# A change to a kernel

A Trainium2 kernel in raw Bass. Each change is traced through the code before it is run; then its result is given, and at the end why.

## The inputs

From the reference program:

~~~python
D_MODEL = 2048
BATCH = 1
SEQ = 256
DEPTH = 1
EPS = 1e-6
NSA_HEAD_DIM = 128
NSA_HEADS = D_MODEL // 256
NSA_KV_GROUPS = 2
NSA_HPG = NSA_HEADS // NSA_KV_GROUPS
NSA_WIDTH = NSA_HEADS * NSA_HEAD_DIM
NSA_KV_WIDTH = NSA_KV_GROUPS * NSA_HEAD_DIM
CMP_BLOCK = 32
CMP_STRIDE = 16
SLC_BLOCK = 64
SLC_TOPK = 16
WINDOW = 512
Q_BLOCK = 128
SEL_BIG = 1e6
RWKV_HEAD_DIM = 64
RWKV_HEADS = D_MODEL // 128
RWKV_WIDTH = RWKV_HEADS * RWKV_HEAD_DIM
W_RANK = 64
A_RANK = 64
G_RANK = 160
LNX_EPS = 64e-5
NSA_COLS = NSA_WIDTH + 6 * NSA_KV_WIDTH + 3 * NSA_HEADS
RWKV_COLS = 3 * RWKV_WIDTH + W_RANK + A_RANK + G_RANK
IN_COLS = NSA_COLS + RWKV_COLS
MIX_WIDTH = NSA_WIDTH + RWKV_WIDTH
MEM_TOKENS = 256
MEM_HEADS = 4
MEM_HEAD_DIM = D_MODEL // MEM_HEADS
N_GROUPS = 4
EXPERTS_PER_GROUP = 8
N_EXPERTS = N_GROUPS * EXPERTS_PER_GROUP
TOP_K_INNER = 2
EXPERT_FF = 256
kernel_name = "hymba_nsa_rwkv7_hiermoe_layer"
~~~

The reference program's inputs, by name, type and shape:

~~~text
x: float32 [1, 256, 2048]
mem: float32 [1, 256, 2048]
ln1_g: float32 [1, 2048]
w_in: float32 [1, 2048, 5944]
cmp_pos_k: float32 [1, 32, 128]
cmp_w1_k: float32 [1, 4096, 128]
cmp_w2_k: float32 [1, 128, 128]
cmp_pos_v: float32 [1, 32, 128]
cmp_w1_v: float32 [1, 4096, 128]
cmp_w2_v: float32 [1, 128, 128]
nsa_norm_g: float32 [1, 1024]
rwkv_mu: float32 [1, 3360]
rwkv_w0: float32 [1, 1024]
rwkv_w_up: float32 [1, 64, 1024]
rwkv_a0: float32 [1, 1024]
rwkv_a_up: float32 [1, 64, 1024]
rwkv_g_up: float32 [1, 160, 1024]
rwkv_k_k: float32 [1, 1024]
rwkv_k_a: float32 [1, 1024]
rwkv_r_k: float32 [1, 16, 64]
rwkv_lnx_g: float32 [1, 1024]
rwkv_lnx_b: float32 [1, 1024]
w_out: float32 [1, 2048, 2048]
ln_mem_g: float32 [1, 2048]
ln2_g: float32 [1, 2048]
wq_mem: float32 [1, 2048, 2048]
wk_mem: float32 [1, 2048, 2048]
wv_mem: float32 [1, 2048, 2048]
wo_mem: float32 [1, 2048, 2048]
ln3_g: float32 [1, 2048]
router_group_w: float32 [1, 2048, 4]
router_group_b: float32 [1, 4]
router_expert_w: float32 [1, 2048, 32]
router_expert_b: float32 [1, 32]
moe_w_gate: float32 [1, 32, 2048, 256]
moe_w_up: float32 [1, 32, 2048, 256]
moe_w_down: float32 [1, 32, 256, 2048]
lnf_g: float32 [2048]
~~~

## The kernel

This version passes the check below. Parts that the changes do not touch are left out, as marked.

~~~python
from contextlib import ExitStack
import concourse.bass as bass
from concourse import mybir
F32 = mybir.dt.float32
F32R = mybir.dt.float32r
I32 = mybir.dt.int32
ALU = mybir.AluOpType
ACT = mybir.ActivationFunctionType
AX = mybir.AxisListType
P = 128
T, D = 256, 2048
NT = T // P
NC = D // P
EPS = 1e-6
HD = 128
NH, NG = 8, 2
# ... lines 17 to 23 left out
SIDES = (tuple(zip(HEADS, HEADS)), tuple(zip(HEADS, HEADS[::-1])))
# ... lines 25 to 39 left out
class Progress:
    def __init__(self, sem, steps):
        self.sem, self.steps, self.n = sem, list(steps), 0
        self.value = {k: i + 1 for i, k in enumerate(self.steps)}
        assert len(self.value) == len(self.steps)
    def at(self, key):
        return self.sem, self.value[key]
    def mark(self, key):
        assert self.steps[self.n] == key, (self.steps[self.n], key)
        self.n += 1
        return self.sem, 1
def decoder_layer(nc, x_in, mem, ln1_g, w_in, cmp_pos_k, cmp_w1_k, cmp_w2_k, cmp_pos_v, cmp_w1_v,
# ... lines 52 to 56 left out
    with ctx:
        def sem(name):
            return ctx.enter_context(nc.semaphore(name))
# ... lines 60 to 64 left out
        def over(name, at, *dims, dtype=F32R):
            return nc.alloc_sbuf_tensor_at(name, [P, *dims], dtype, offset=arena_base + 4 * at)
# ... lines 67 to 87 left out
        hT_at = fixed.at
        hT = fixed.take(NC, T)
        concat_at = fixed.at
# ... lines 91 to 104 left out
        x_slot = over("tokens", start, NT, D, dtype=F32)
        r1 = Region(start, ARENA)
        qT = r1.take(NH, T)
        kvc = r1.take(4, T)
# ... lines 109 to 128 left out
        first_square_junk = over("first_square_junk", -(-r1.at // 8) * 8, NT, D, dtype=mybir.dt.bfloat16)
# ... lines 130 to 143 left out
        HI = 47744
        assert r1.at <= HI
        piece_at = [2 * UN, 2 * UN + 2 * PW, 3 * UN, 3 * UN + 2 * PW, HI + 8 * T, HI - 2 * PW - 384]
        blk = over("compress_blocks", piece_at[-1], 2, CMP, 32, dtype=F32)
        r1.at = piece_at[4] + 2 * PW
# ... lines 149 to 151 left out
        zer = over("zeros", r1.at, P)[:, :]
        r1.take(P)
        diag_at = r1.at
        dg = over("norm_diagonals", diag_at, NT, P, dtype=F32)
# ... lines 156 to 158 left out
        kmT = r2.take(NC, T)
        vm = r2.take(NT, D)
        keep2 = r2.at
        biasw = r2.take(2, T)
        hc = r2.take(2, 32)
        hc2 = r2.take(2, 32)
        hc3 = r2.take(2, 32)
        w2 = r2.take(2, P)
        kcmp = r2.take(32)
        vcmp = r2.take(2, P)
        sm_at = r2.at
        sm = r2.take(2, 2 * T + 16)
        pr = r2.take(2, 2 * T + 16)
        pT = r2.take(2, 5, P)
        ya = r2.take(NT, NH * HD)
        w1_home = (kmT.rearrange("p c t -> p (c t)"), over("compress_v_weights", sm_at, UN, dtype=F32)[:, :])
        assert sm_at + UN <= r2.at
        mxs = r2.take(2, 4)
        sums = r2.take(2, 4)
        coef = r2.take(2, 4)
# ... lines 179 to 184 stand in the diff
        rwkv_hi = over("rwkv_outputs_hi", start, NC // 2, T)
        square_junk = over("square_junk", start + NC // 2 * T, NT, D, dtype=mybir.dt.bfloat16)
        assert start + NC * T <= nsa_end
        x = r3.take(NT, D)
        x_end = r3.at
        mp = r3.take(2, 2, T)
        mpT = r3.take(2, 2, T)
        mst = r3.take(2, 2, 8)
        query_factor, query_minus = r3.take(2), r3.take(2)
        oT = concatT
        qmT = over("memory_queries", start, NC, T, dtype=F32)
        HU = UN // 2
        entries_end = start + NC * 2 * T
        assert entries_end + NT * 2 * T <= keep2 - UN
        units_at = (keep2 - UN, 0, UN, 2 * UN, 3 * UN, concat_at, ARENA - UN, hT_at)
        expert_unit = [over(f"expert_unit{i}", at, UN, dtype=F32)[:, :] for i, at in enumerate(units_at)]
        h3 = over("h3_by_chunk", start, NC, 2, NT, P)
        hs = over("entries_by_expert", start, NC, 2 * T, dtype=F32)
        r5 = Region(x_end, ARENA - UN)
        lnp, rb = r5.take(NC), r5.take(36)
        hs_pair = over("pair_entries", -(-r5.at // 8) * 8, NC, P, dtype=F32)
# ... lines 206 to 211 left out
        r5.at = -(-r5.at // 8) * 8
        def take_over(name, *dims):
            v = over(name, r5.at, *dims)
            r5.take(*dims)
            return v
        late_square_junk = over("late_square_junk", entries_end, 2, NT, 512, dtype=mybir.dt.bfloat16)
# ... lines 218 to 220 left out
        tTs = over("hidden_turned", entries_end + 2 * NT * P, 2, 2, P, dtype=F32)
        G = over("slot_onehots", r5.at, NT, 4 * CAP, dtype=F32)
        r5.take(NT, 4 * CAP)
        Gt = over("scatter_onehots", entries_end, 2, NT, P)
        G_all = over("entry_onehots", entries_end, NT, 2 * T)
# ... lines 226 to 243 left out
        lspl = [over(f"loop_split{i}", at, 2, HU) for i, at in
                enumerate((2 * UN, 3 * UN, ARENA - 2 * UN, ARENA - UN))]
        over_hT, over_concat = over("act_over_hT", hT_at, NC, T), over("act_over_concat", concat_at, NC, T)
        lnf = expert_unit[unit_of(NPAIR - 1, 0, 0) % NSLOT][:, 0:D]
        final_junk = over("final_square_junk", units_at[unit_of(NPAIR - 1, 0, 0) % NSLOT] + D, 8, 512,
# ... lines 249 to 275 left out
        bank = [banks[:, i, :] for i in range(8)]
# ... lines 277 to 293 left out
        nsa_order = [[("q", 0)], [("q", 1)], [], [("kc", 0), ("vc", 0), ("q", 2), ("q", 3), ("ks", 0), ("kw", 0),
                                                  ("vs", 0), ("vw", 0)]]
        nsa_col = {("q", i): 256 * i for i in range(4)}
        nsa_col.update({("kc", 0): 1024, ("vc", 0): 1280, ("ks", 0): 1536, ("vs", 0): 1792,
                        ("kw", 0): 2048, ("vw", 0): 2304})
        FIRST = len(units)
        for g in range(NGRP):
            if g + 1 < NGRP:
                rkv(g + 1)
            for key in nsa_order[g]:
                units.append((key, win, nsa_col[key]))
        NW = len(units)
        wkm = wk_mem[0].rearrange("(c p) n -> p c n", p=P)
        wvm = wv_mem[0].rearrange("(c p) n -> p c n", p=P)
        mem_units = [("mk", i) for i in range(8)] + [("mv", i) for i in range(8)]
        for w, i in mem_units:
            units.append(((w, i), wkm if w == "mk" else wvm, i * UC))
        NU = len(units)
        PIECES = 4 * NU
        WPIECES = 4 * NW
        MPIECES = PIECES - WPIECES
        keys = [k for k, _, _ in units]
        index = {k: n for n, k in enumerate(keys)}
# ... lines 317 to 321 left out
        piece_hi, piece_lo, piece_read = sem("piece_hi"), sem("piece_lo"), sem("piece_read")
        s_first = sem("first_unit_low_chunks_loaded")
        s_prm, s_ln1 = sem("params_loaded"), sem("first_gain_loaded")
        s_up = sem("up_loaded")
        s_gates = sem("gate_weights_loaded")
        s_mem = [sem(f"mem_tile{tt}_loaded") for tt in range(NT)]
        s_w2 = sem("w2_loaded")
        s_x = sem("x_loaded")
        x_tile = [sem(f"x_tile{tt}_loaded") for tt in range(NT)]
        s_w1 = [sem(f"compress_weights{i}_loaded") for i in range(2)]
        s_late = sem("late_params_loaded")
        s_out = sem("out_stored")
        dve_self, act_self, pool_self = sem("dve_self"), sem("act_self"), sem("pool_self")
        class Chain:
            def __init__(self, eng, s):
                self.eng, self.s, self.n = eng, s, 0
            def __call__(self, ins):
                self.n += 1
# ... lines 340 to 346 stand in the diff
        act_c = Progress(sem("act_params"), ["tm"])
        LV = range(1, 6)
        FLIPPED = ((0, 1), (0, 2), (1, 2), (0, 1), (0, 1))
        def away(lv, c):
            return sum(c in chunks for chunks in FLIPPED[:lv - 1]) % 2
        def inverse_at(lv, c, pi):
            return 4 * (pi ^ away(lv, c)) + c if lv else 2 * c + pi
        def turned_inverse_at(lv, c, pi):
            if lv == 0:
                return 2 * c + pi
            same = c in FLIPPED[lv - 1]
            return 4 * same + 2 * sum((d in FLIPPED[lv - 1]) == same for d in range(c)) + pi
        def level_banks(lv):
            return [2 + 2 * ((lv - 1 + i) % 3) for i in range(3)]
        TURNED = (lambda g: ("trb", g, 0), lambda g: ("trb", g, 1), lambda g: ("trv", g), lambda g: ("Z0", g))
        pe_rw = Progress(sem("pe_rwkv"), [
# ... lines 363 to 369 left out
        act_rw = Progress(sem("act_rwkv"), [
# ... lines 371 to 374 left out
        dve_rw = Progress(sem("dve_rwkv"), [
# ... lines 376 to 382 left out
        pool_rw = Progress(sem("pool_rwkv"), [
# ... lines 384 to 390 left out
        act_n = Progress(sem("act_norm"), [k for n in NORMS + ("nf",) for k in ([("n1", q, tt) for tt in range(NT) for q in ("sq", "sqrt")]
                                               if n == "n1" else ([] if n in SUMMED else [(n, "sq")]) + [(n, "sqrt")])])
        dve_n = Progress(sem("dve_norm"), [k for n in NORMS for k in
# ... lines 394 to 400 left out
        act_h1 = Progress(sem("tokens_hi"), range(8))
        act_mh = Progress(sem("mem_hi"), range(8))
        dve_ml = Progress(sem("mem_lo"), range(8))
        pe_n = Progress(sem("pe_norm"), [(n, f) for n in NORMS for f in range(fills[n])])
        HT = [(h, tt) for h in range(NH) for tt in range(NT)]
        NHT = len(HT)
        pe_a = Progress(sem("pe_nsa"), ["h", "sum", "kv"] + [
# ... lines 408 to 410 left out
        dve_a = Progress(sem("dve_nsa"), ["cube", "gelu", "kcmp"] + [
            k for i in range(NHT) for k in (("m", i), ("p", i))])
        act_a = Progress(sem("act_nsa"), ["hcw", "hc", "th"] + [
# ... lines 414 to 416 left out
        pool_a = Progress(sem("pool_nsa"), ["blk"])
# ... lines 418 to 425 left out
        def loop_source(wv_, n, i, s):
            if n == 1:
                return wv_[:, :, bass.ds((2 * i + s) * UC, UC)]
            k = NC // 2 * (s ^ (n == 0))
            return wv_[:, k:k + NC // 2, bass.ds((2 * i) * UC, WC)]
# ... lines 431 to 434 left out
        pe_m = Progress(sem("pe_mem"), [k for w, h in MEM_ORDER
                                        for k in ([(w, h, 0), (w, h, 1)] if w == "s" else [(w, h)])])
        dve_m = Progress(sem("dve_mem"), [k for h in range(MH) for k in
                                          [("m", h, 0), ("m", h, 1), ("p", h, 0), ("p", h, 1)]])
        act_m = Progress(sem("act_mem"), [k for w, h in MEM_ORDER
# ... lines 440 to 446 left out
        pe_r = Progress(sem("pe_router"), ["flat", "logits", "pos", "cnt"])
        dve_r = Progress(sem("dve_router"), ["flat", "h3lo", "goh", "chosen", "routed", "gd", "all0", "all", "base", "posm", "m2", "ovi", "weights"])
        act_r = Progress(sem("act_router"), [("h3hi", i) for i in range(NLU // 2)] + ["flat", "ge", "e2"])
# ... lines 450 to 474 left out
        def part(f):
# ... lines 476 to 479 left out
        GAPS.append(32 * NW - sum(GAPS))
        def raw_unit(n):
            if keys[n] == "misc2":
                return slot(n % 2)[:, 0:NC * 56].rearrange("p (c n) -> p c n", n=56)
            return unit_kc(n % 2)
        def raw_piece(p):
            n, i = divmod(p, 4)
            if keys[n] == "misc2" or keys[n][0] in TOKMAJOR:
                return raw_unit(n)[:, 4 * i:4 * i + 4, :]
            return raw_unit(n)[:, 8 * (i % 2):8 * (i % 2) + 8, i // 2 * P:i // 2 * P + P]
        def piece_buffer(p):
            m = p - WPIECES
            if m < NPW:
                return pieces[p % NPW]
            return pieces[NPW if m % NPB == NPW else (WPIECES + m % NPB) % NPW]
        def piece_earlier(p):
            return p - (NPW if p < WPIECES + NPW else NPB)
        def piece_turn(p):
            return {1: 1, 3: 2}[p] if p < 4 else p - 1
        def read_turn(p):
            return {1: 3, 2: 2}.get(p, p + 1)
        def piece_half(p, part):
            n = p // 4
            if keys[n] == "misc2":
                return piece_buffer(p)[:, part, 0:4 * 56].rearrange("p (c n) -> p c n", n=56)
            return piece_buffer(p)[:, part, :].rearrange("p (c n) -> p c n", n=UC if keys[n][0] in TOKMAJOR else P)
# ... lines 506 to 517 left out
        def h3_part(part, tt, i):
            return h3[:, :, part, tt, P // PAIRS * i:P // PAIRS * (i + 1)]
# ... lines 520 to 527 left out
        def _(sp):
            def load(n):
                key, src, c0 = units[n]
                if n >= 2:
                    sp.wait_ge(piece_lo, 4 * (n - 2) + 2)
                    if n == 2:
                        sp.wait_ge(*pool_c.at(("first", 2)))
                if key == "misc2":
# ... lines 536 to 544 left out
            for half, landed in enumerate((s_first, raw_full[0])):
# ... lines 546 to 572 left out
            for n in range(2, NW):
# ... lines 574 to 579 left out
            load(NW)
            for i, (w) in enumerate((cmp_w1_k, cmp_w1_v)):
                sp.dma_start(w1_home[i].rearrange("p (l f) -> p l f", l=CMP),
                             w[0].rearrange("(l d) f -> d l f", d=HD)).then_inc(s_w1[i], 16)
            for i, w in enumerate((cmp_w2_k, cmp_w2_v)):
                sp.dma_start(w2[:, i, :], w[0]).then_inc(s_w2, 16)
            for n in range(NW + 1, NU):
                load(n)
            def load_unit(expert, kind, i, full):
                if kind < 2:
                    for gu, src in enumerate((moe_w_gate, moe_w_up)):
                        w = src[0, bass.ds(expert, 1)].rearrange("e (p c) n -> p (e c) n", p=P)
                        sp.dma_start(gate_up_unit(i)[:, gu], w[:, kind * (NC // 2):kind * (NC // 2) + NC // 2, :])\
                            .then_inc(full, 16)
                else:
                    w = moe_w_down[0, bass.ds(expert, 1)].rearrange("e (c p) n -> p (e c) n", p=P)
# ... lines 596 to 600 left out
            for n, (_, w) in enumerate(LOOPS):
                wv_ = w.rearrange("(c p) n -> p c n", p=P)
                if n == 0:
                    for s in range(2):
                        sp.wait_ge(piece_lo, 4 * (NU - 2 + s) + 2)
# ... lines 606 to 700 left out
            with sp.If(nov > 0):
                with sp.Fori(0, ROUNDS - 1) as r:
                    with sp.Fori(0, NPAIR) as j:
                        v = r * NPAIR + j
                        sp.wait_ge(over_done, v + 1)
                        for kind in range(3):
                            for e in range(2):
                                load_unit(j * 2 + e, kind, 2 * kind + e + 1, over_full)
            for f in range(8):
                tt, q = divmod(f, 4)
                cs = slice(q * (D // 4), q * (D // 4) + D // 4)
                sp.wait_ge(*dve_n.at(("nf", "out", f)))
                sp.dma_start(out[0, tt * P:tt * P + P, cs], x[:, tt, cs]).then_inc(s_out, 16)
            sp.wait_ge(s_out, 128)
        @block.tensor
        def _(pe):
# ... lines 717 to 732 stand in the diff
                if key == "misc2":
                    c = 4 * (r // 8) + r % 8
                    if r % 8 >= 4:
                        return
                    for t, (x_, w_) in enumerate(PASSES):
                        mm = pe.matmul(b[0:56, 0:T], w(w_)[:, c % 4, :], hidden_x(x_, c),
                                       start=c + t == 0, stop=c == NC - 1 and t == 2)
                    if r % 8 == 3:
                        mm.then_inc(piece_read, 1)
                    return
                if key[0] in TOKMAJOR:
                    if r == 0:
                        pe.matmul(b2(n % 2, 4), zer, bc(zer.unsqueeze(1), 4, P), start=True, stop=False)
                    half = k % 8 // 4
                    c = 4 * (p % 4) + k % 4
                    for x_, w_ in PASSES:
                        mm = pe.matmul(b[:, half * UC:half * UC + UC], hidden_x(x_, c)[:, half * P:half * P + P],
                                       w(w_)[:, k % 4, :], start=False, stop=r == 2 * NC - 1 and x_ == 1)
                else:
                    half, c = divmod(r, NC)
                    for t, (x_, w_) in enumerate(PASSES):
                        mm = pe.matmul(b[:, half * T:half * T + T], w(w_)[:, k % 8, :], hidden_x(x_, c),
                                       start=c + t == 0 and n > 0, stop=c == NC - 1 and t == 2 and n + half > 0)
                if k % 8 == 7:
                    mm.then_inc(piece_read, 1)
            def pieces_of(p):
                return lambda part: piece_half(p, part)
            filling = Filling(GAPS, 0, 32 * NW)
# ... lines 761 to 763 left out
            def norm_transpose(name, f, src, by, free, place=part):
# ... lines 765 to 773 left out
            def token_transpose(name, f, added, free):
                tt, c4 = part(f)
                pe.wait_ge(out_loop, added + f + 3)
# ... lines 777 to 790 left out
            def first_products(c0, passes):
                for c in range(c0, c0 + 4):
                    for x_, w_ in passes:
                        mm = pe.matmul(bank[0][:, 0:T], piece_half(0, w_)[:, c, :], hidden_x(x_, c), start=False, stop=False)
# ... lines 795 to 800 left out
            first_products(0, PASSES[0:2])
            first_transpose(6)
            pe.wait_ge(*act_h1.at(3))
            first_products(4, PASSES[0:2])
            first_transpose(7)
            first_products(0, PASSES[2:])
            first_products(4, PASSES[2:]).then_inc(piece_read, 1)
# ... lines 808 to 816 left out
            for n in range(FIRST):
                if n:
                    gap()
                if n == FIRST - 2:
                    pe.wait_ge(*act_proj.at("misc2"))
# ... lines 822 to 838 left out
            for g in range(NGRP):
# ... lines 840 to 885 left out
                def turned(lv, b):
                    for n in range(4):
                        for pi in range(2):
                            for r, o in SIDES[pi]:
                                if lv < 3:
                                    l, rr = BK[r, n % 2, pi, chunk(2 * lv - 2 + n // 2)], ident[r, r]
                                elif lv == 3:
# ... lines 893 to 897 left out
                for lv in LV:
# ... lines 899 to 905 left out
                    for c in range(NCH):
                        for pi in range(2):
                            e, s = divmod(inverse_at(lv, c, pi), 4)
# ... lines 909 to 920 left out
                    if lv < 5:
                        for c in range(NCH):
                            for pi in range(2):
                                e, s = divmod(inverse_at(lv, c, pi), 4)
# ... lines 925 to 931 left out
                    for c_pair in zip(*flipped_last):
                        for pi in range(2):
                            for c in c_pair:
                                e, s = divmod(turned_inverse_at(lv, c, pi), 4)
# ... lines 936 to 941 left out
                for c in range(NCH):
                    tt, c2 = divmod(c, 2)
# ... lines 944 to 1027 left out
            for f in range(8):
                norm_transpose("nm", f, vm, None, lambda i: dve_ml.at(i))
# ... lines 1030 to 1038 left out
            filling2 = Filling(GAPS2, 8 * WPIECES, 8 * PIECES)
# ... lines 1040 to 1051 left out
            def nsa_scores(i):
# ... lines 1053 to 1059 left out
                lhs = qT[:, h, tt * P:tt * P + P]
# ... lines 1061 to 1089 left out
                                  start=n == 0, stop=False)
                        n += 1
                pe.matmul(o, t_[:, 4, :], vcmp[:, h // 4, :], start=False, stop=True)\
                  .then_inc(*pe_a.mark(("o", i)))
            for i in range(NHT + 2):
                if i < NHT:
                    nsa_scores(i)
                    gap2()
                if 0 < i <= NHT:
                    nsa_transposes(i - 1)
                    gap2()
                if i > 1:
                    nsa_values(i - 2)
                    gap2()
            gap2()
            pe.wait_ge(*dve_n.at(("na", "scaled")))
# ... lines 1106 to 1111 stand in the diff
                    pe.wait_ge(out_loop, n * NLU + max(2, 2 * q))
                    for s in range(2):
                        for h in range(2):
                            pe.wait_ge(loop_lo, 4 * q + 2 * (NLU * n + s) + h + 1)
                            pe.wait_ge(src_lo, src_ready[s])
                            for half in range(2):
                                b = bank[2 * (q % 2) + half][:, :]
                                for c in range(NC // 4):
                                    cc = NC // 2 * (s ^ turn) + NC // 4 * h + c
                                    for k, (x_, y_) in enumerate(PASSES):
                                        end = s + h == 2 and c == NC // 4 - 1 and k == 2
                                        mm = pe.matmul(b, src(x_, cc)[:, half * P:half * P + P],
                                                       lspl[2 * s + h][:, y_, c * WC:c * WC + WC],
                                                       start=s + h + c + k == 0, stop=end)
                                if s + h == 2 and half == 0:
                                    mm.then_inc(pe_first, 1)
                        mm.then_inc(pe_loop, 1)
            def turned_part(h, half, c0, passes, first=False, last=False):
                for c in range(c0, c0 + NC // 4):
                    for k, (x_, y_) in enumerate(passes):
                        at = c * UC + half * P
                        mm = pe.matmul(bank[half][:, 0:UC], lspl[h][:, y_, at:at + P], normed(x_, NC // 2 * h + c),
                                       start=first and c + k == 0, stop=last and c == NC // 2 - 1 and k == 2)
                return mm
            def looped_first(n, moved):
# ... lines 1137 to 1141 left out
                turned_part(0, 0, 0, PASSES[0:2], first=True)
                moved(5)
                turned_part(0, 1, 0, PASSES[0:2], first=True)
                for half in range(2):
                    turned_part(0, half, 0, PASSES[2:])
                moved(6)
                pe.wait_ge(src_hi, SRC_N2 + 4)
                for half in range(2):
                    turned_part(0, half, 4, PASSES[0:2])
                moved(7)
                for half in range(2):
                    turned_part(0, half, 4, PASSES[2:])
                pe.wait_ge(loop_lo, 2 * NLU * n + 2)
                for c0 in (0, 4):
                    pe.wait_ge(src_lo, SRC_N2 + (6 if c0 == 0 else 8))
                    for half in range(2):
                        mm = turned_part(1, half, c0, PASSES, last=c0 == 4)
                mm.then_inc(pe_loop, 1)
            def looped_turned(n, src, src_ready):
                for s in range(1, 2):
                    pe.wait_ge(out_loop, n * NLU + s + 1)
                    for h in range(2):
                        pe.wait_ge(loop_lo, 2 * (NLU * n + s) + h + 1)
                        for half in range(2):
                            for c in range(NC // 2):
                                for k, (x_, y_) in enumerate(PASSES):
                                    at = c * UC + half * P
                                    mm = pe.matmul(bank[2 * s + half][:, 0:UC], lspl[2 * s + h][:, y_, at:at + P],
                                                   src(x_, NC // 2 * h + c),
                                                   start=h + c + k == 0, stop=h == 1 and c == NC // 2 - 1 and k == 2)
                    mm.then_inc(pe_loop, 1)
                with pe.Fori(1, NLU // 2) as i:
                    for s in range(2):
                        pe.wait_ge(out_loop, n * NLU + s + 1 + 2 * i)
                        for h in range(2):
                            pe.wait_ge(loop_lo, 4 * i + 2 * (NLU * n + s) + h + 1)
                            pe.wait_ge(src_lo, src_ready[h])
                            for half in range(2):
                                b = bank[2 * s + half][:, 0:UC]
                                for c in range(NC // 2):
                                    for k, (x_, y_) in enumerate(PASSES):
                                        at = c * UC + half * P
                                        mm = pe.matmul(b, lspl[2 * s + h][:, y_, at:at + P], src(x_, NC // 2 * h + c),
                                                       start=h + c + k == 0, stop=h == 1 and c == NC // 2 - 1 and k == 2)
                        mm.then_inc(pe_loop, 1)
            def mixed(x_, c):
                if x_:
                    return over_concat[:, c, :]
                return over_hT[:, c, :] if c < NC // 2 else rwkv_hi[:, c - NC // 2, :]
            def normed(x_, c):
                return (over_concat, over_hT)[x_][:, c, :]
# ... lines 1193 to 1195 left out
            def memory_scores(h):
                if h == 0:
                    pe.wait_ge(out_loop, 2 + 2 * NLU)
                for tt in range(NT):
                    if h >= 2:
                        pe.wait_ge(*act_m.at(("e", h - 2, tt)))
                    for j in range(4):
                        mm = pe.matmul(score_bank(h, tt)[:, 0:T], qmT[:, 4 * h + j, tt * P:tt * P + P],
                                       kmT[:, 4 * h + j, :], start=j == 0, stop=j == 3)
# ... lines 1205 to 1214 left out
            def memory_values(h):
# ... lines 1216 to 1219 left out
                elif h >= 2:
# ... lines 1221 to 1227 left out
            for what, h in MEM_ORDER:
                if what == "s":
                    memory_scores(h)
                elif what == "t":
# ... lines 1232 to 1271 left out
            def gather(c, tiles=range(NT)):
                if c >= 4:
                    pe.wait_ge(act_hs if c % 2 else dve_hs, (c - 4) // 2 + 1)
                for tt in tiles:
                    for part in range(2):
                        mm = pe.matmul(bank[gather_bank(c)][:, :], h3[:, c, part, tt, :], G_all[:, tt, :],
                                       start=tt + part == 0, stop=tt + part == 2)
# ... lines 1279 to 1287 left out
            def pair_slots(p):
# ... lines 1289 to 1294 left out
                elif p:
# ... lines 1296 to 1303 left out
            def gate_up(p, q):
# ... lines 1305 to 1313 left out
                elif p == 1:
                    pe.wait_ge(pool_pair, max(q, 1))
                elif q % 2 == 0:
# ... lines 1317 to 1321 left out
                elif (p, q) in ((0, 0), (1, 0), (0, 2)):
# ... lines 1323 to 1346 left out
            def late_down(p, q):
# ... lines 1348 to 1351 left out
                elif q == 0:
# ... lines 1353 to 1369 left out
            def scatter(p, q):
                for f in (2 * q, 2 * q + 1):
# ... lines 1372 to 1375 left out
                    elif f < 2:
# ... lines 1377 to 1467 left out
        def _(act):
# ... lines 1469 to 1480 left out
            def copy_out(n):
                key = keys[n]
                act.wait_ge(piece_read, 4 * n + 4)
                i = n % 2
                if key == "misc":
                    ins = nc.scalar.copy(zraw[:, 0:2, 1:T + 1], b2(i))
                elif key == "misc2":
                    nc.scalar.copy(zraw[0:32, 3, 1:T + 1], bank[i][0:32, 0:T])
                    ins = A(gate_rows[32:56, :], bank[i][32:56, 0:T], ACT.Tanh, scale=0.5)
                elif key[0] == "rkv":
                    act.wait_ge(*(dve_rw.at(("mix", key[1] - 1)) if key[1] else dve_c.at("mixm")))
                    ins = nc.scalar.copy(zraw[:, 2 * key[2]:2 * key[2] + 2, 1:T + 1], b2(i))
                else:
                    j = key[1]
                    if key[0] in ("vs", "vw"):
                        dst = vsw[:, ("vs", "vw").index(key[0])]
# ... lines 1497 to 1503 stand in the diff
                ins.then_inc(*act_proj.mark(key))
            def ready(func, k):
                A(warmed[:, 2 * k:2 * k + 2], warm, func)
            act.wait_ge(*pool_c.at("warm"))
            ready(ACT.Sqrt, 0)
            for tt in range(NT):
                act.wait_ge(x_tile[tt], 16)
                A(first_square_junk[:, tt, :], x_slot[:, tt, :], ACT.Square, accum_out=rms_s[:, tt:tt + 1])\
                    .then_inc(*act_n.mark(("n1", "sq", tt)))
                act.wait_ge(*dve_n.at(("n1", "var", tt)))
                A(rms_s[:, tt:tt + 1], rms_r[:, tt:tt + 1], ACT.Sqrt).then_inc(*act_n.mark(("n1", "sqrt", tt)))
            act.wait_ge(*dve_c.at("ln1"))
            def normed_hi(name, f, gain, dst, place=part):
                tt, c4 = place(f)
                act.wait_ge(*pe_n.at((name, f)))
                for j in range(4):
                    c = 4 * c4 + j
                    ins = A(dst(c)[:, tt * P:tt * P + P], bank[4 + f % 4][:, j * P:j * P + P], ACT.Copy, scale=col(gain + c))
                return ins
            def chunk_hi(c):
                return hid_hi[c // 8][:, c % 8, :]
            def piece_rounded(p):
                n, i = divmod(p, 4)
                if i == 0 or p == 1:
                    act.wait_ge(raw_full[n % 2], 16 * (n // 2 + 1))
                    if keys[n] == "misc2":
                        act.wait_ge(s_gates, 16)
                if p == WPIECES + NPW:
                    act.wait_ge(*pe_a.at("h"))
                elif piece_earlier(p) >= 0:
                    act.wait_ge(piece_read, read_turn(piece_earlier(p)))
                nc.scalar.copy(piece_half(p, 0), raw_piece(p)).then_inc(piece_hi, 1)
            filling = Filling(GAPS, 0, 32 * NW)
            def gap():
                old, new = filling.step()
                for p in range(old // 8, new // 8):
                    if p + NPW < WPIECES + 4:
                        piece_rounded(p + NPW)
                    if p % 4 == 3:
                        copy_out(p // 4)
# ... lines 1544 to 1556 left out
            for g in range(NGRP):
# ... lines 1558 to 1578 left out
                for lv in LV:
                    if lv < 5:
                        _, x_bank, turned_bank_ = level_banks(lv)
                        act.wait_ge(*pe_rw.at(("X", g, lv, 0)))
                        nc.scalar.copy(X[:, 0].rearrange("p a b c -> p a (b c)"), banks[:, x_bank:x_bank + 2, 0:4 * CH])\
# ... lines 1584 to 1589 left out
                        nc.scalar.copy(dst, banks[:, turned_bank_:turned_bank_ + 2, 0:4 * CH]
# ... lines 1591 to 1594 left out
                for c in range(NCH):
                    if c:
                        act.wait_ge(*pe_rw.at(("Z", g, c)))
                        nc.scalar.copy(flat(Zs), bank[2][:, 0:2 * CH]).then_inc(*act_rw.mark(("Zs", g, c)))
# ... lines 1599 to 1603 left out
                nc.scalar.copy(tA, banks[:, 6:8, 0:T]).then_inc(*act_rw.mark(("ys", g)))
# ... lines 1605 to 1609 left out
                gap()
            for tt in range(NT):
                act.wait_ge(s_mem[tt], 16)
                ins = A(mem_square_junk, vm[:, tt, :], ACT.Square, accum_out=rms_s[:, tt:tt + 1])
                if tt == 0:
                    act_self_(ins)
            ins.then_inc(*act_n.mark(("nm", "sq")))
            root("nm")
            gap()
            gap()
            def mem_split(f0, f1):
                for f in range(f0, f1):
                    normed_hi("nm", f, c_lnm, chunk_hi).then_inc(*act_mh.mark(f))
            filling2 = Filling(GAPS2, 8 * WPIECES, 8 * PIECES)
            def gap2():
                old, new = filling2.step()
# ... lines 1626 to 1633 stand in the diff
                ins = nc.scalar.copy(hcw[:, i, :], bank[2 + i][:, 0:P])
            ins.then_inc(*act_a.mark("hcw"))
            mem_split(4, 8)
            act.wait_ge(*pe_a.at("sum"))
            nc.scalar.copy(flat(hc), bank[2][:, P:P + 64]).then_inc(*act_a.mark("hc"))
            act.wait_ge(*dve_a.at("cube"))
            A(hc3[:, :, 0:2 * NCMP], hc2[:, :, 0:2 * NCMP], ACT.Tanh, scale=0.7978845608028654)\
                .then_inc(*act_a.mark("th"))
            for p in range(WPIECES + 4, WPIECES + NPB):
                piece_rounded(p)
            gap2()
            gap2()
            def rwkv_outputs_hi(h):
                c = slice(NC // 4 * h, NC // 4 * h + NC // 4)
                return nc.scalar.copy(rwkv_hi[:, c, :], concatT[:, NC // 2 + NC // 4 * h:3 * NC // 4 + NC // 4 * h, :])
            SC = HD ** -0.5
            for i in range(NHT + 2):
# ... lines 1651 to 1666 left out
                if 0 < i <= NHT:
# ... lines 1668 to 1675 left out
                    nc.scalar.copy(flat(t_[:, 0:4]).rearrange("p (a b) -> p a b", a=2)[:, :, 0:nk], b2(5)[:, :, 0:nk])
                    nc.scalar.copy(t_[0:NCMP, 4, :], bank[6][0:NCMP, 0:P]).then_inc(*act_a.mark(("t", i - 1)))
# ... lines 1678 to 1680 left out
                if i > 1:
                    h, tt = HT[i - 2]
                    act.wait_ge(*pe_a.at(("o", i - 2)))
                    nc.scalar.copy(ya[:, tt, h * P:h * P + P], bank[7][:, 0:P]).then_inc(*act_a.mark(("o", i - 2)))
# ... lines 1685 to 1690 left out
            def loop_half(s, h):
                nc.scalar.copy(lspl[2 * s + h][:, 0, :], slot(s)[:, h * HU:h * HU + HU]).then_inc(loop_hi, 1)
# ... lines 1693 to 1696 left out
            def squares(i, n):
                for tt in range(NT):
# ... lines 1699 to 1701 left out
                    A(late_square_junk[:, i % 2, tt, :] if n else square_junk[:, tt, bass.ds(i * WC, WC)], x[:, tt, bass.ds(i * WC, WC)], ACT.Square,
                      accum_out=rms_p[:, tt, bass.ds(i, 1)]).then_inc(squared, 1)
            def loop_stream(n, out_copy=False, last=False, square_last=True):
                def step(i, s, weights):
                    if out_copy or weights:
                        act.wait_ge(pe_loop, 2 * i + n * NLU + s + 1)
                    if out_copy:
                        for half in range(2):
                            ins = nc.scalar.copy(qmT[:, bass.ds(4 * i + 2 * s + half, 1), :],
# ... lines 1711 to 1733 left out
            act.wait_ge(piece_read, PIECES - 2)
# ... lines 1735 to 1749 left out
            for what, h in MEM_ORDER:
# ... lines 1751 to 1757 left out
                elif what == "t":
# ... lines 1759 to 1761 left out
                    nc.scalar.copy(flat(mpT[:, h % 2]), turned_bank(h)[:, :]).then_inc(*act_m.mark(("t", h)))
                else:
                    act.wait_ge(*pe_m.at(("o", h)))
                    for j in range(2):
                        ins = nc.scalar.copy(over_concat[:, 4 * h + 2 * j:4 * h + 2 * j + 2, :], b2(output_banks(h)[j]))
# ... lines 1767 to 1779 left out
            nc.scalar.copy(lgT[0:36, :], bank[2][0:36, 0:T]).then_inc(*act_r.mark("flat"))
# ... lines 1781 to 1786 left out
            def gathered(q, first):
# ... lines 1788 to 1791 left out
                for e in range(2):
                    ins = nc.scalar.copy(hs_pair[:, o, e * CAP:e * CAP + CAP], hs[:, o, bass.ds(first[e], CAP)])
# ... lines 1794 to 1796 left out
            def hidden(b):
                return nc.scalar.copy(tTs[:, b, :, :], b2(b, 4)[:, 0:2, :])
            def down_hi(q):
                return nc.scalar.copy(osp[q % 2][:, 0, :], bank[4 + q][:, :])
            def pair_hidden(p):
                act.wait_ge(pe_trh, p + 1)
                hidden(p % 2).then_inc(act_tT, 1)
# ... lines 1804 to 1830 left out
            def square(f):
                q, tt = divmod(f, 2)
# ... lines 1833 to 1847 left out
            with act.If(nov > 0):
                A(warmed[:, 0:2], warm, ACT.Tanh)
                with act.Fori(0, ROUNDS - 1) as r:
                    with act.Fori(0, NPAIR) as j:
# ... lines 1852 to 1856 left out
                        hidden(0).then_inc(over_tT, 1)
# ... lines 1858 to 1871 left out
        def _(dve):
# ... lines 1873 to 1892 left out
            def normed_out(name, f, gcol):
                tt, c4 = part(f)
# ... lines 1895 to 1898 left out
            def normed_lo(f, gain, dst, hi, place=part):
# ... lines 1900 to 1917 left out
            def piece_rest(p):
                dve.wait_ge(piece_hi, piece_turn(p))
                V.tensor_tensor(piece_half(p, 1), raw_piece(p), piece_half(p, 0).bitcast(F32), ALU.subtract)\
                    .then_inc(piece_lo, 1)
            filling, passed, issued = Filling(GAPS, 0, 32 * NW), [0], [NPW]
            def gap(most=PIECES):
                ready = min(passed[0] + NPW, WPIECES + 4, issued[0] + most)
# ... lines 1925 to 1928 left out
            def chunk_hi(c):
                return hid_hi[c // 8][:, c % 8, :]
            for f in range(8):
                dve.wait_ge(*act_h1.at(f))
                normed_lo(f, c_ln1, lambda c: hid_lo[:, c, :], chunk_hi, by_half).then_inc(*dve_n.mark(("n1", "out", f)))
# ... lines 1934 to 1950 left out
            dve.wait_ge(*act_proj.at("misc2"))
# ... lines 1952 to 1962 left out
            for g in range(NGRP):
                def mix(j):
                    dve.wait_ge(*act_proj.at(("rkv", g, j)))
# ... lines 1966 to 2074 left out
                dve.wait_ge(*act_rw.at(("sq2", g)))
                link(V.reciprocal(small_v, small_v))
                V.tensor_copy(by_head(tC), bc(small_v.unsqueeze(2), 8, CH)).then_inc(*dve_rw.mark(("vn", g)))
                dve.wait_ge(*pe_rw.at(("vb", g)))
                link(V.tensor_tensor(tB, tB, b2(4), ALU.mult))
                for pi in range(2):
                    ins = V.tensor_scalar(tB[:, pi, :], tB[:, pi, :], col(c_lg + 2 * g + pi), col(c_lb + 2 * g + pi),
                                          ALU.mult, ALU.add)
                link(ins)
                link(V.tensor_tensor(tB, tB, tI, ALU.add))
                V.tensor_tensor(concatT[:, 8 + 2 * g:10 + 2 * g, :], tB, b2(5), ALU.mult)\
                    .then_inc(*dve_rw.mark(("out", g)))
                gap()
            gap()
            scaled_rows("nm", vm, D)
            gap()
            for p in range(issued[0], WPIECES + 4):
# ... lines 2092 to 2098 stand in the diff
                passed2[0] = filling2.step()[1] // 8
            for f in range(8):
                dve.wait_ge(*act_mh.at(f))
                normed_lo(f, c_lnm, lambda c: hid_lo[:, c, :], chunk_hi).then_inc(*dve_ml.mark(f))
            dve.wait_ge(*act_a.at("hc"))
            link(V.tensor_tensor(hc2v, hcv, hcv, ALU.mult))
            link(V.tensor_scalar(hc2v, hc2v, 0.044715, 1.0, ALU.mult, ALU.add))
            V.tensor_tensor(hc2v, hc2v, hcv, ALU.mult).then_inc(*dve_a.mark("cube"))
            dve.wait_ge(*act_a.at("th"))
            link(V.scalar_tensor_tensor(out=hcv, in0=hc3v, scalar=1.0, in1=hcv, op0=ALU.add, op1=ALU.mult))
            V.tensor_scalar(hcv, hcv, 0.5, None, ALU.mult).then_inc(*dve_a.mark("gelu"))
            dve.wait_ge(*pool_c.at("nsa"))
            dve.wait_ge(*pe_a.at("kv"))
            V.tensor_copy(kcmp[:, 0:2 * NCMP], bank[3][:, 0:2 * NCMP])
            V.tensor_copy(flat(vcmp)[0:NCMP], bank[3][0:NCMP, P:3 * P]).then_inc(*dve_a.mark("kcmp"))
            for p in range(WPIECES + 4, WPIECES + NPB):
                piece_rest(p)
# ... lines 2116 to 2180 left out
            def loop_stream(n, residual=True, last=False):
                def step(i, s, weights):
                    if residual and s == 1:
                        for tt in range(NT):
# ... lines 2185 to 2188 left out
                            xs = x[:, tt, bass.ds(i * WC, WC)]
# ... lines 2190 to 2299 left out
            for tt, key in enumerate(("all0", "all")):
                link(V.tensor_scalar(G_all[:, tt, :], iota_e, last_entry[:, tt:tt + 1], None, ALU.is_equal))
                V.scalar_tensor_tensor(out=G_all[:, tt, :], in0=iota_e, scalar=first_entry[:, tt:tt + 1],
                                       in1=G_all[:, tt, :].bitcast(F32), op0=ALU.is_equal, op1=ALU.add)\
                    .then_inc(*dve_r.mark(key))
# ... lines 2305 to 2353 left out
            def pair_copied(o, first):
                for e in range(2):
                    ins = V.tensor_copy(hs_pair[:, o, e * CAP:e * CAP + CAP], hs[:, o, bass.ds(first[e], CAP)])
# ... lines 2357 to 2363 left out
            def slots(turned, at, b, c0, into):
                V.tensor_copy(Gt[:, into, :, :], bank[turned][:, at:at + 2 * P].rearrange("p (a b) -> p a b", a=2))
                V.tensor_scalar(half_factor[:, into:into + 1], bank[b][:, c0:c0 + 1], 0.5, None, ALU.mult)
                for e in range(2):
                    o = slice(e * CAP, e * CAP + CAP)
                    ins = V.tensor_copy(slot_weight[o, into:into + 1], bank[b][o, c0 + 1 + e:c0 + 2 + e])
# ... lines 2370 to 2378 left out
            def hidden(p):
# ... lines 2380 to 2389 left out
            def added(b, f):
                xs = x[:, f % 2, f // 2 * 512:f // 2 * 512 + 512]
                return TT(xs, xs, bank[b][:, :], ALU.add)
            def add(p, f):
                dve.wait_ge(pe_sc, 8 * p + f + 1)
                added(scatter_bank(f) if p < NPAIR - 2 else last_bank(f), f).then_inc(dve_sc, 1)
# ... lines 2396 to 2416 left out
            hidden(0)
            hidden(1)
            outputs(0)
            for p in range(2, NPAIR):
# ... lines 2421 to 2423 left out
                hidden(p)
            nov = dve.value_load(count_i[0:1, 0:1], min_val=0, max_val=1)
            down(NPAIR - 2, 0)
            for p in (NPAIR - 2, NPAIR - 1):
                for q in range(4):
                    if q < 3:
                        down(p, q + 1)
                    elif p < NPAIR - 1:
# ... lines 2432 to 2434 left out
            with dve.If(nov > 0):
                dve.wait_ge(squared, SUMMED["nf"] - 4)
                V.tensor_copy(osum[:, 0:1], osum[:, 1:2]).then_inc(over_done, 1)
                with dve.Fori(0, ROUNDS - 1) as r:
# ... lines 2439 to 2448 left out
                    with dve.Fori(0, NPAIR) as j:
# ... lines 2450 to 2452 left out
                        V.tensor_copy(round_weights, comb[:, :, bass.ds(j, 1), :].rearrange("p t o c -> p t (o c)"))
                        V.tensor_copy(round_pos, posm[:, :, bass.ds(j * 2, 2)]).then_inc(over_g, 1)
# ... lines 2455 to 2459 left out
                        pair_copied(slice(0, NC), [dve.value_load(base_i[0:1, bass.ds(j * 2 + e, 1)], min_val=0,
# ... lines 2461 to 2468 left out
                        for q in range(4):
                            dve.wait_ge(over_hi, v * 4 + q + 1)
                            down_lo(q).then_inc(over_lo, 1)
                            for f in (2 * q, 2 * q + 1):
                                dve.wait_ge(over_sc, v * 8 + f + 1)
                                added(3 - f % 2, f).then_inc(over_add, 1)
# ... lines 2475 to 2478 left out
            for f in range(8):
                tt, q = divmod(f, 4)
# ... lines 2481 to 2485 left out
        def _(pool):
# ... lines 2487 to 2502 left out
            for k, B in enumerate((2, 4, 8, 16, 32, 64)):
# ... lines 2504 to 2510 left out
            for p in (0, 2):
                link(G_.tensor_copy(piece_half(p, 0), raw_piece(p)))
                G_.tensor_tensor(piece_half(p, 1), raw_piece(p), piece_half(p, 0).bitcast(F32), ALU.subtract)\
# ... lines 2514 to 2557 left out
            pool.wait_ge(*act_proj.at(("vc", 0)))
            for i in range(2):
                G_.memset(blk[:, i, :, 2 * NCMP:], 0.0)
                for n in range(NG):
                    kv = kvc[:, 2 * i + n, :].rearrange("p (m r) -> p m r", r=STRIDE)
# ... lines 2563 to 2598 left out
            def copied_pair(p):
                first = [pool.value_load(base_i[0:1, 2 * p + e:2 * p + e + 1], min_val=0, max_val=2 * T - CAP)
                         for e in range(2)]
                def copied(c0, c1):
                    for e in range(2):
                        ins = G_.tensor_copy(hs_pair[:, c0:c1, e * CAP:e * CAP + CAP], hs[:, c0:c1, bass.ds(first[e], CAP)])
# ... lines 2605 to 2636 left out
def kernel(**inputs):
# ... lines 2638 to 2647 left out
    for i, (shape, dtype) in enumerate(_OUTS):
# ... lines 2649 to 2652 left out
    got = tuple(r.results[0][f"out_{i}_dram"] for i in range(len(_OUTS)))
    return got[0]
~~~

## The check

Each version is built for the chip and then run in the instruction-level simulator with its race detector on. The run must end, and the outputs must be finite and agree with the reference within bounds. A version can fail by a data race, a semaphore race, a deadlock, NaN or inf, wrong values, a read of memory that it has not written, or a refusal by the build. The simulator fills memory that was never written with NaN and refuses most reads of bytes that still belong to an earlier tile.

## Change 1, to the kernel above

~~~diff
--- before.py
+++ after.py
@@ -179,6 +179,13 @@
         assert r2.at <= piece_at[-1]
         hid_hi = (over("hidden_hi_low_chunks", concat_at, 8, T), over("hidden_hi_high_chunks", HI, 8, T))
         hid_lo = over("hidden_lo_chunks", hT_at, NC, T)
+        both_low = over("hidden_lo_and_hi_low_chunks", hT_at, 2, NC, T)
+        apart = HI - hT_at - 8 * T
+        both_high = over("hidden_lo_and_hi_high_chunks", hT_at + 8 * T, apart + 8 * T)
+        def hidden_both(c):
+            if c < 8:
+                return both_low[:, :, c, :]
+            return bass.AP(both_high, (c - 8) * T, [(apart + 8 * T, P), (apart, 2), (1, T)])
         pieces = [over(f"piece{i}", at, 2, PW) for i, at in enumerate(piece_at)]
         mem_square_junk = over("mem_square_junk", sm_at + UN, D, dtype=mybir.dt.bfloat16)[:, :]
         r3 = Region(keep2, ARENA)
@@ -340,7 +347,8 @@
                 ins.then_inc(self.s, 1)
                 self.eng.wait_ge(self.s, self.n)
         TOKMAJOR = ("vs", "vw", "mv")
-        act_proj = Progress(sem("act_projection_copied"), keys)
+        act_proj = Progress(sem("act_projection_copied"), [k for k in keys if k[0] != "mk"])
+        mk_low, mk_copied = sem("mem_keys_low_sum_copied"), sem("mem_keys_half_copied")
         pool_c = Progress(sem("pool_constants"), ["warm", "clear", "ident", ("first", 0), ("first", 2), "masks", "nsa", "padded", "sums", "moe"])
         pe_c = Progress(sem("pe_params"), ["ln1", "prm", "gates"])
         dve_c = Progress(sem("dve_params"), ["ln1", "prm", "mixm", "gds", "gates"])
@@ -717,16 +725,41 @@
             PASSES = ((0, 0), (0, 1), (1, 0))
             def hidden_x(part, c):
                 return hid_lo[:, c] if part else hid_hi[c // 8][:, c % 8]
+            def key_product(n, i, r):
+                half, c = divmod(r, NC)
+                b, p = bank[half], 4 * n + r // 8
+                if c == 0:
+                    if i:
+                        pe.wait_ge(mk_copied, 2 * i - 1 + half)
+                    else:
+                        pe.wait_ge(*act_proj.at(keys[n - 2 + half]))
+                if i == 0 and r in (0, NC // 2):
+                    pe.wait_ge(*dve_ml.at(3 if r == 0 else 7))
+                if r % 8 == 0:
+                    pe.wait_ge(piece_lo, piece_turn(p))
+                w = lambda part: piece_half(p, part)[:, r % 8, :]
+                def with_both():
+                    return pe.matmul(b.rearrange("p (a b) -> p a b", a=2), w(0), hidden_both(c), start=c == 0, stop=c == NC - 1)
+                if c == 0:
+                    with_both()
+                mm = pe.matmul(b[:, 0:T], w(1), hid_hi[c // 8][:, c % 8], start=False, stop=c == NC - 1)
+                if c:
+                    mm = with_both()
+                if r % 8 == 7:
+                    mm.then_inc(piece_read, 1)
             def product(k):
                 n, r = divmod(k, 2 * NC)
                 key, p = keys[n], k // 8
                 b = bank[n % 2]
-                if r == 0 and n >= 2:
+                if key[0] == "mk":
+                    return key_product(n, key[1], r)
+                if key in (("mv", 0), ("mv", 1)):
+                    if r == 0:
+                        pe.wait_ge(mk_copied, 15 + key[1])
+                elif r == 0 and n >= 2:
                     pe.wait_ge(*act_proj.at(keys[n - 2]))
                 if n == 0 and r == NC // 2:
                     pe.wait_ge(*dve_n.at(("n1", "out", 7)))
-                if n == NW and r in (0, NC // 2):
-                    pe.wait_ge(*dve_ml.at(3 if r == 0 else 7))
                 if k % 8 == 0:
                     pe.wait_ge(*(pool_c.at(("first", p)) if p in (0, 2) else (piece_lo, piece_turn(p))))
                 w = pieces_of(p)
@@ -1106,6 +1139,7 @@
             for f in range(4):
                 norm_transpose("na", f, ya, None, None)
             pe.wait_ge(*act_proj.at(keys[-1]))
+            pe.wait_ge(mk_copied, 16)
             pe.nop().then_inc(out_loop, 2)
             def looped_tokens(n, src, src_ready, turn=0):
                 for q in range(PAIRS):
@@ -1497,7 +1531,7 @@
                     elif key[0] == "mv":
                         dst = vm[:, :, j * UC:j * UC + UC]
                     else:
-                        into, at = {"q": (qT, 2 * j), "kc": (kvc, 0), "vc": (kvc, 2), "mk": (kmT, 2 * j),
+                        into, at = {"q": (qT, 2 * j), "kc": (kvc, 0), "vc": (kvc, 2),
                                     "ks": (ksw, 0), "kw": (ksw, 2)}[key[0]]
                         dst = into[:, at:at + 2, :]
                     ins = nc.scalar.copy(dst, b2(i))
@@ -1626,8 +1660,13 @@
                 for p in range(old // 8, new // 8):
                     if p + NPB < PIECES:
                         piece_rounded(p + NPB)
-                    if p % 4 == 3:
-                        copy_out(p // 4)
+                    n, i = divmod(p, 4)
+                    if keys[n][0] == "mk":
+                        if i % 2:
+                            act.wait_ge(piece_read, p + 1)
+                            nc.scalar.copy(kmT[:, 2 * keys[n][1] + i // 2, :], bank[i // 2][:, 0:T]).then_inc(mk_low, 1)
+                    elif i == 3:
+                        copy_out(n)
             mem_split(0, 4)
             act.wait_ge(*pe_a.at("h"))
             for i in range(2):
@@ -2092,7 +2131,17 @@
                 piece_rest(p)
             hcv, hc2v, hc3v = (t[:, :, 0:2 * NCMP] for t in (hc, hc2, hc3))
             filling2, passed2, issued2 = Filling(GAPS2, 8 * WPIECES, 8 * PIECES), [WPIECES], [WPIECES + NPB]
+            added = [WPIECES]
+            def keys_out(p):
+                n, i = divmod(p, 4)
+                j = 2 * keys[n][1] + i // 2
+                dve.wait_ge(mk_low, j + 1)
+                V.tensor_tensor(kmT[:, j, :], kmT[:, j, :], bank[i // 2][:, T:2 * T], ALU.add).then_inc(mk_copied, 1)
             def gap2():
+                for p in range(added[0], passed2[0]):
+                    if p % 2 and keys[p // 4][0] == "mk":
+                        keys_out(p)
+                added[0] = passed2[0]
                 for p in range(issued2[0], min(passed2[0] + NPB, PIECES)):
                     piece_rest(p)
                 issued2[0] = max(issued2[0], passed2[0] + NPB)
~~~

### Trace

1. The diff, in order.
- SBUF views: `both_low` at `hT_at`, `both_high` at `hT_at + 8 * T`, and the hand-built access pattern `hidden_both(c)`.
- `act_proj` loses the `mk` keys; semaphores `mk_low` and `mk_copied` are added.
- PE: `key_product` for `mk` units, using bank 0 for half 0 and bank 1 for half 1. `product` gets new waits for `mv` 0 and 1, and the `dve_ml` wait moves.
- PE: `pe.wait_ge(mk_copied, 16)` before the `out_loop` nop.
- ACT: `mk` leaves the `copy_out` table; `gap2` copies columns 0:T of a bank to `kmT` and increments `mk_low`.
- DVE: `keys_out` adds columns T:2T to `kmT` and increments `mk_copied`; it runs at the head of the next `gap2`.

2. Do the views name the right bytes? T=256 and NC=16, so `hid_lo` has 4096 elements at `hT_at`. `concat_at` is `fixed.at` straight after `hT = fixed.take(NC, T)`, hence `hT_at + 4096`. `both_low[:, 1, c]` is `concat_at + 256c`, the low-chunk `hid_hi`. For c=8, `both_high` offset 0 is `hT_at + 2048`, which is low chunk 8. Adding `apart` gives HI, the start of `hid_hi[1]`. For c=15, offset 1792 gives low chunk 15 and HI+1792. The tensor row is `apart + 8 * T`, equal to the partition step, and the last element ends at the row end. The addresses hold.

3. Is the step encodable? The Trainium skill's SBUF page reports a code generation failure at a step of 32768 elements. `apart` = 47744 - 2048 - `hT_at` = 45696 - `hT_at`. Work slots sit at 0, 4096, 8192 and 12288 (`units_at`), each 4096 long, and `hT_at` is a separate slot in the same tuple. With `hT_at` at or above 16384, `apart` is at most 29312. The start of `fixed` is left out, but this layout puts it there. The partition dimension stays in dim 0, and both later steps remain inside the row.

4. Is the wide matmul legal? The moving operand is 2 x 256 = 512 columns, and the output is 512 fp32, one bank. Both are at the limit given by the skill's TensorE page. Stationary `w(0)` is 128 columns of F32R and the moving view is F32R as well.

5. Are the sums and accumulation flags right? At c=0 `with_both()` goes first with start=True, clearing the bank and writing all 512 columns: lo·w_hi in 0:T, hi·w_hi in T:2T. Then `w(1)` times `hid_hi` adds in 0:T. At c=7, `w(1)` goes first, then both, start=False. At c=15 the narrow one carries stop=True and the wide one still adds after it. Does that stop break the addition? The skill's PSUM page says the last flag behaves as 0x0, so the bits remain and the sum accumulates. Columns 0:T plus T:2T contain all three `PASSES` terms. Piece index r//8 = 2*half + c//8 matches `raw_piece`.

6. First `mk` unit: who frees banks 0 and 1? The unit list is misc, misc2, 12 rkv and 10 NSA units, so NW=24. Half 0 waits on `keys[22]` (bank 0), half 1 on `keys[23]` (bank 1). Both are in the reduced `act_proj`. The `dve_ml` waits at r=0 and r=8 are preserved for i=0; `normed_lo` follows `act_mh`, so the hi data is covered too.

7. Later units. `keys_out` runs j=0..15 in order, giving value j+1. For i=1, half 0 waits for 1 (j=0) and half 1 for 2 (j=1). For i=4: 7 (j=6), 8 (j=7). For i=7: 13 (j=12), 14 (j=13). Every wait covers the previous tenant of the same bank. `mv` 0 is unit 32, bank 0, and waits for 15, which is j=14. `mv` 1 waits for 16, j=15, bank 1. `mv` 2 waits on `mv` 0 in `act_proj`. The bank turnover is closed.

8. Does ACT copy finished sums? For i odd it waits on `piece_read` p+1. For unit 24, p=97 gives 98: pieces 96 and 97, half 0. p=99 gives 100, half 1. PE increments at r%8==7, attached to the wide matmul, which is last of its piece. The `kmT` slice index is 2*unit + half, the same as in `keys_out`.

9. Can ACT and DVE collide in a bank or in `kmT`? DVE waits for `mk_low` j+1, attached to the ACT copy, before reading both `kmT[:, j]` and the same bank. PE rewrites that bank only after `mk_copied`. DVE takes one PSUM input and one SBUF input, a legal pair. `w1_home[0]` aliases `kmT`, but ACT waits on `pe_a` "h" before any `gap2`, as the printed order shows, so the compression weights are already used.

10. Does `memory_scores` see final `kmT`? PE itself passes `wait_ge(mk_copied, 16)` before the loops, and the sixteenth increment completes the last add. The added line covers DVE's adds.

11. Can the one-gap lag of `keys_out` deadlock? DVE gap m emits adds for pieces passed through gap m-1. PE starting half q (product 16q) needs half q-2, complete at 16(q-1). If a gap begins at `old`, trouble requires `old` < 16(q-1) and `new` > 16q, hence at least 18 products. There are 512 products over 48 gaps in the attention loop plus a few more, about 10 each. An average gap closes: from 24 to 34 it starts half 2, half 0 finished at 16 and DVE adds it in the same-numbered gap. PE gaps already depended on `piece_rest` of earlier DVE gaps. Values in `GAPS2` are left out; one large early gap could matter, though adjacent gaps on ACT suggest there is slack there. This cannot be settled from the printed lines.

12. Does the new DVE wait close a cycle otherwise? `keys_out` in gap m needs ACT gap m-1 and PE gap m-1. `piece_rest` in the same gap already waited for `piece_hi` of p+NPB, emitted by ACT gap m-1 after the same `piece_read`. No new kind of edge. The final `mk` piece is 127 of 160, so many later gaps flush it.

13. Weighing. Addresses, flags, counts and data handoffs close. The riskiest new access is DVE's read of bank columns T:2T and its in-place `kmT` add; `dve.wait_ge(mk_low, j + 1)` closes it, and the PE wait `2 * i - 1 + half` guards reuse. The remaining doubt is a deadlock from an unseen large gap, then a builder objection to the long-step view. The forecast is a pass.

Verdict before the run: it passes the check (chance of passing: 77 in 100).

### Result

The version read memory that it had not written, or went out of bounds.

~~~text
RuntimeError: Attempt to read data for sbuf tensor hidden_lo_and_hi_low_chunks_58 (id: 18) accessed memory that's potentially conflicting with
  - hidden_hi_low_chunks_55 (line 66, 
~~~

## Trying a fix

The message, cut after "(line 66,", says that a read through `hidden_lo_and_hi_low_chunks` touches bytes that still belong to `hidden_hi_low_chunks`. ACT's `mem_split` writes the high parts through `hid_hi`, and DVE's `normed_lo` writes the low parts through `hid_lo`. `with_both()` then reads both through `both_low`, a third tensor placed over them, to which nothing was ever written. The addresses are right; the owner of the bytes is not. The line `both_low = over(...)` sets this off, and `both_high` repeats the slip for chunks 8 to 15. A repair has to let one tensor own the writes and the reads. Since the wide read joins low chunks 8 to 15 with those at `HI`, a single tensor from `hT_at` to `HI + 8 * T` serves, with `hid_hi` and `hid_lo` as views of it.

~~~diff
--- before.py
+++ after.py
@@ -178,13 +178,13 @@
         coef = r2.take(2, 4)
         assert r2.at <= piece_at[-1]
-        hid_hi = (over("hidden_hi_low_chunks", concat_at, 8, T), over("hidden_hi_high_chunks", HI, 8, T))
-        hid_lo = over("hidden_lo_chunks", hT_at, NC, T)
-        both_low = over("hidden_lo_and_hi_low_chunks", hT_at, 2, NC, T)
-        apart = HI - hT_at - 8 * T
-        both_high = over("hidden_lo_and_hi_high_chunks", hT_at + 8 * T, apart + 8 * T)
+        hidden_row = HI - hT_at + 8 * T
+        hidden_parts = over("hidden_parts", hT_at, hidden_row)
+        def hidden_view(at, n):
+            return hidden_parts[:, at - hT_at:at - hT_at + n * T].rearrange("p (c t) -> p c t", t=T)
+        hid_hi = (hidden_view(concat_at, 8), hidden_view(HI, 8))
+        hid_lo = hidden_view(hT_at, NC)
         def hidden_both(c):
-            if c < 8:
-                return both_low[:, :, c, :]
-            return bass.AP(both_high, (c - 8) * T, [(apart + 8 * T, P), (apart, 2), (1, T)])
+            apart = concat_at - hT_at if c < 8 else HI - hT_at - 8 * T
+            return bass.AP(hidden_parts, c * T, [(hidden_row, P), (apart, 2), (1, T)])
         pieces = [over(f"piece{i}", at, 2, PW) for i, at in enumerate(piece_at)]
         mem_square_junk = over("mem_square_junk", sm_at + UN, D, dtype=mybir.dt.bfloat16)[:, :]
~~~

Every write and read of the hidden parts now goes through `hidden_parts`, at the same addresses as before, so no read meets bytes of another name. The last element of `hidden_both(15)` is `hidden_row - 1`. The new risk is the long extent, which spans many other tensors; it is harmless if ownership goes by written bytes rather than by whole tensors. A left-out line may need a tensor handle, and the gap sizes may still hide a deadlock. A pass is more likely than not. Chance of passing: 70 in 100.

The patched version stopped with an error in the simulator.

~~~text
RuntimeError: I-5366: start=False matmul into banks outside an open accumulation group in that PSUM bank (none started, already stopped, or the data belongs to another group): missing start=True?
~~~

### A second try, on top of the first

The refused read is gone, so the first cause held, and a fault that it hid now shows. I-5366 reports a `start=False` matmul outside an open accumulation group, "already stopped" among its reasons. In `key_product` the narrow matmul with `w(1)` carries `stop=c == NC - 1`. For every `c` above 0 it runs before `with_both()`. At `c` = 15 it therefore closes the group in its bank, and the wide matmul follows with `start=False`. Trace step 5 looked only at the written-bits, which survive a stop; the simulator also keeps the group's state. The change's order of the two matmuls, with a stop on both, set this off. The stop has to stand only on the last matmul of the half, the wide one, so the narrow one takes `stop=False`.

~~~diff
--- before.py
+++ after.py
@@ -743,5 +743,5 @@
                 if c == 0:
                     with_both()
-                mm = pe.matmul(b[:, 0:T], w(1), hid_hi[c // 8][:, c % 8], start=False, stop=c == NC - 1)
+                mm = pe.matmul(b[:, 0:T], w(1), hid_hi[c // 8][:, c % 8], start=False, stop=False)
                 if c:
                     mm = with_both()
~~~

In each half the wide matmul at `c` = 0 opens the group over all 512 columns, every later one finds it open, and the wide matmul at `c` = 15 closes it. The narrow writes fall inside that group, as the `TOKMAJOR` products fall inside the one opened with `zer`. The sums are unchanged. Still unproven are the one-gap lag of `keys_out`, which depends on left-out gap sizes, and the races after this point; neither looks likely to fail. Chance of passing: 80 in 100.

The patched version passed the check.

The pass confirms both repairs: shared ownership removed the refused read, and the moved stop, tested alone on the first try's version, removed the group error. It also shows that the long extent of `hidden_parts` and the lag of `keys_out` do no harm in this run; the patched version was not run on a chip. The patch only quiets the check: addresses, products and sums are unchanged, and the only matmul flag that it changes is a stop. It adds no order and gives up no part of the change.

## Why change 1 failed

The simulator charges bytes to the tensor that wrote them, a rule that comes from its message and the stated check. Before the change, `hidden_x` read through `hid_hi` and `hid_lo`, the same names that were written.

The second rule, as the simulator's message puts it, is that here a matmul with `start=False` needs a group still open in its bank. The old `product` put the stop on the last pass of a half, `c == NC - 1 and t == 2`, so no further matmul of that half followed it.

On a chip neither fault shows. The addresses were right, and PE waits on `dve_ml`, whose increments follow `act_mh`, so the data has landed. The Trainium skill's PSUM page says that setting `last_mm` has no observable effect, so the last wide matmul would still have added. The repairs satisfy the simulator's bookkeeping.

The trace in hindsight. Step 2 closed with "The addresses hold", comparing offsets of `both_low` and `both_high` with the old tensors. That sentence is true, but the trace went on as if equal bytes made the read legal, and never asked which name had written them. `over` calls `nc.alloc_sbuf_tensor_at(name, ...)` for each view, and the new names appear in no write. With the check's words about bytes "that still belong to an earlier tile", that pointed to the refusal before the run. Step 13 then ranked the `T:2T` read as the riskiest new access, though the new views were. Its "Addresses, flags, counts and data handoffs close" did not hold for the flags under this check.

Step 3's arithmetic concerns encoding only, and step 4's widths were accepted. Step 5 asked the right question about the early `stop` but answered it for the chip alone; the first try's run shows that the simulator refuses it.

Step 11 left the lagged add open as a possible deadlock. The patched version keeps that add as it was and ran to the end, so the left-out gap sizes did not cause one.

To carry over. When a change reads existing bytes through a newly allocated overlapping SBUF tensor, check that the writes go through that same tensor; matching addresses and correct waits do not satisfy this simulator's ownership check. When it reorders the matmuls of a group, check that the stop stands only on the last one, even where a chip ignores the flag.
